# A change to a kernel

A Trainium2 kernel in raw Bass. Each change is traced through the code before it is run; then its result is given, and at the end why.

## The inputs

From the reference program:

~~~python
D_MODEL = 1024
BATCH = 1
SEQ = 256
DEPTH = 1
DEC_BATCH = 8
DEC_SEQ = 4
PAST_LEN = 2048
PAGE_SIZE = 128
HEAD_DIM = 64
N_ATT_HEADS = 12
ATT_WIDTH = N_ATT_HEADS * HEAD_DIM
CONV_GROUPS = 4
CONV_WIDTH = D_MODEL - ATT_WIDTH
CONV_K = 3
DILATION_PATTERNS = ((128, 1), (512, 4), (2048, 16))
WINDOW_MAX = max(w for w, _ in DILATION_PATTERNS)
Q_BLOCK = 128
ROPE_THETA = 10000.0
N_EXPERTS = 32
TOP_K = 4
D_FF = D_MODEL
SWIGLU_ALPHA = 1.702
SWIGLU_LIMIT = 7.0
MOE_BLOCK = 128
NORM_EPS = 1e-6
NEG_INF = -1e30
IN_PROJ_WIDTH = 3 * ATT_WIDTH + 3 * CONV_WIDTH
IN_SPLITS = (ATT_WIDTH, 2 * ATT_WIDTH, 3 * ATT_WIDTH,
             3 * ATT_WIDTH + CONV_WIDTH, 3 * ATT_WIDTH + 2 * CONV_WIDTH)
kernel_name = 'hybrid_dilated_attn_shortconv_moe_step'
_drawn_inputs = setup_inputs
def setup_inputs(seed: int = 0) -> dict:
    key = jax.random.key(seed)
    ks = jax.random.split(key, 32)
    f32 = jnp.float32
    wbuf = min(WINDOW_MAX, PAST_LEN)
    def nrm(k, shape, scale=1.0):
        return jax.random.normal(k, shape, f32) * scale
    L = DEPTH
    return {
        'x_prompt': nrm(ks[0], (BATCH, SEQ, D_MODEL)),
        'x_sample': nrm(ks[1], (DEC_BATCH, DEC_SEQ, D_MODEL)),
        'cache_k': nrm(ks[2], (L, DEC_BATCH, wbuf, N_ATT_HEADS, HEAD_DIM)),
        'cache_v': nrm(ks[3], (L, DEC_BATCH, wbuf, N_ATT_HEADS, HEAD_DIM)),
        'state_conv': nrm(ks[4], (L, DEC_BATCH, CONV_K - 1, CONV_WIDTH)),
        'c_prompt': nrm(ks[5], (BATCH, D_MODEL)),
        'c_sample': nrm(ks[6], (DEC_BATCH, D_MODEL)),
        'w_ada': nrm(ks[7], (L, D_MODEL, 6 * D_MODEL), D_MODEL ** -0.5),
        'b_ada': nrm(ks[8], (L, 6 * D_MODEL), 0.02),
        'g_norm_mix': 1.0 + nrm(ks[9], (L, D_MODEL), 0.02),
        'w_in': nrm(ks[10], (L, D_MODEL, IN_PROJ_WIDTH), D_MODEL ** -0.5),
        'conv_w': nrm(ks[11], (L, CONV_K, CONV_WIDTH), CONV_K ** -0.5),
        'g_attn_out': 1.0 + nrm(ks[12], (L, ATT_WIDTH), 0.02),
        'g_conv_out': 1.0 + nrm(ks[13], (L, CONV_WIDTH), 0.02),
        'w_out': nrm(ks[14], (L, D_MODEL, D_MODEL), D_MODEL ** -0.5),
        'g_norm_ffn': 1.0 + nrm(ks[15], (L, D_MODEL), 0.02),
        'w_router': nrm(ks[16], (L, D_MODEL, N_EXPERTS), D_MODEL ** -0.5),
        'b_router': nrm(ks[17], (L, N_EXPERTS), 0.01),
        'w_gate': nrm(ks[18], (L, N_EXPERTS, D_MODEL, D_FF), D_MODEL ** -0.5),
        'b_gate': nrm(ks[19], (L, N_EXPERTS, D_FF), 0.01),
        'w_up': nrm(ks[20], (L, N_EXPERTS, D_MODEL, D_FF), D_MODEL ** -0.5),
        'b_up': nrm(ks[21], (L, N_EXPERTS, D_FF), 0.01),
        'w_down': nrm(ks[22], (L, N_EXPERTS, D_FF, D_MODEL), D_FF ** -0.5),
        'b_down': nrm(ks[23], (L, N_EXPERTS, D_MODEL), 0.01),
        'g_final': 1.0 + nrm(ks[24], (D_MODEL,), 0.02),
    }
def setup_inputs(seed=0):
    import zlib
    import numpy as np
    out = dict(_drawn_inputs(seed))
    spreads = {}
    factors = {'g_conv_out': 3.043,
     'b_router': 4.713,
     'b_gate': 21.771,
     'b_up': 27.427,
     'b_down': 25.168,
     'g_final': 8.153,
     'g_attn_out': 3.022}
    for name, (base, spread) in spreads.items():
        noise = np.random.default_rng([zlib.crc32(name.encode()), seed]).standard_normal(out[name].shape)
        drawn = base * np.exp(spread * noise) if base else spread * noise
        out[name] = __import__('jax').numpy.asarray(drawn.astype(out[name].dtype))
    for name, factor in factors.items():
        out[name] = (out[name] * factor).astype(out[name].dtype)
    return out
~~~

## The kernel

This version passes the check below. Parts that the changes do not touch are left out, as marked.

~~~python
import math
from contextlib import ExitStack
import concourse.bass as bass
from concourse import mybir
F32 = mybir.dt.float32
I32 = mybir.dt.int32
U32 = mybir.dt.uint32
ALU = mybir.AluOpType
ACT = mybir.ActivationFunctionType
AX = mybir.AxisListType
ds = bass.ds
P = 128
D = 1024
KD = D // P
SEQ = 256
NSEQ = 8
TS = 4
NSAMP = NSEQ * TS
NT = SEQ + NSAMP
HEADS = 12
HD = 64
PAIRS = HEADS // 2
ATT = HEADS * HD
CONV = D - ATT
KA, KC = ATT // P, CONV // P
NIN = 3 * ATT + 3 * CONV
# ... lines 27 to 30 left out
NEG = -1e30
LIMIT = 7.0
ALPHA = 1.702
SCALE = HD ** -0.5
RECENT = 4
# ... lines 36 to 43 stand in the diff
IN_PIECES = NIN // 256
OUT_PIECES = D // 256
FRONT_PIECES = ADA_PIECES + IN_PIECES + OUT_PIECES
EXP_PIECES = 12
EARLY = 8
# ... lines 49 to 55 left out
def program(nc, x_prompt, x_sample, cache_k, cache_v, state_conv, c_prompt, c_sample,
# ... lines 57 to 61 left out
    with ctx:
        def sb(name, shape, dt=F32):
            return ctx.enter_context(nc.sbuf_tensor(name, shape, dt))
        def sem(name):
            return ctx.enter_context(nc.semaphore(name))
        ring = sb("ring", [P, SLOTS, PIECE])
        xT = sb("xT", [P, KD, NT])
        hT = sb("hT", [P, KD, NT])
        NA = (2 * CHUNKS * ATT) + 3 * 3 * ATT + KD * NT
        arena = sb("arena", [P, NA])
        def view(off, *shape):
            n = math.prod(shape)
            a = arena[:, off:off + n]
            if len(shape) == 2:
                a = a.rearrange("p (a b) -> p a b", b=shape[1])
            if len(shape) == 3:
                a = a.rearrange("p (a b c) -> p a b c", b=shape[1], c=shape[2])
            return a
        o_k, o_v = 0, CHUNKS * ATT
        o_z = 2 * CHUNKS * ATT
        o_s = o_z + 9 * ATT
        K = view(o_k, CHUNKS, ATT)
        V = view(o_v, CHUNKS, ATT)
        Z = view(o_z, 3, 3 * ATT)
        scratch = view(o_s, KD, NT)
        xtok = view(o_z, 3, D)
        crow = view(o_z + 3 * D, D)
        csig = view(o_v, D)
        vrows = view(o_z + 4 * D, P)
        srows = view(o_z + 4 * D + P, CONV)
        rstd = view(o_k, NT)
        rstd_c = view(o_k + NT, NT)
        rope1 = view(o_v, ATT)
        rope2 = view(o_v + ATT, ATT)
        BCU = view(o_s, 3 * KC, NT)
        CES = view(o_s + 3 * KC * NT, KC, NSEQ * 6)
        NCS = 2 + 2 * NSEQ
        CO = view(o_s + 3 * KC * NT + KC * NSEQ * 6, KC, NCS)
        COT = view(o_s + 3 * KC * NT + KC * NSEQ * 6 + KC * NCS, CONV)
# ... lines 101 to 108 stand in the diff
        ye = view(o, 3, D)
        brow = [view(o + D * b, D) for b in range(3)]
        o += 3 * D
        gate_rows, up_rows = view(o, D), view(o + D, D)
        o_y = o; o += 2 * D
# ... lines 114 to 143 left out
        xe = view(o_s, KD * NT)
        actT = hT[:, :, :].rearrange("p k n -> p (k n)")
        ytok = view(0, 3, D)
        ident = sb("ident", [P, P])
        ones = sb("ones", [P, P])
        vec = sb("vec", [P, 86])
        mods = sb("mods", [P, 48, 9])
        gs1 = sb("gs1", [P, KD, 9])
        gs2 = sb("gs2", [P, KD, 9])
# ... lines 153 to 163 stand in the diff
        ps = ctx.enter_context(nc.psum_tensor("ps", [P, 8, 512], F32))
        g_mix, g_ffn, g_fin = vec[:, 48:56], vec[:, 56:64], vec[:, 64:72]
        g_cat = vec[:, 72:80]
        taps = vec[:, 80:86]
        piece_in = [sem(f"piece_in{s}") for s in range(SLOTS)]
        pieces_used = sem("pieces_used")
        pe_passed = sem("pe_passed")
        in_rows = sem("in_rows")
        in_x = sem("in_x")
        in_tab = sem("in_tab")
        in_moe = sem("in_moe")
        k_in = [sem(f"k_in{c}") for c in range(CHUNKS)]
        v_in = sem("v_in")
        k_used = sem("k_used")
        v_used = sem("v_used")
        out_kv = sem("out_kv")
        out_end = sem("out_end")
        dve_step = sem("dve_step")
        (vec_T, vec_copied, x_T, x_copied, silu, c_T, c_copied, c_sig,
         ones_set, x_sq, cat_sq, x1_sq, x2_sq, x_ss, att_ss, conv_ss,
         x1_ss, x2_ss, x_std, att_std, conv_std, x1_std, x2_std, h_ready,
         rope_done, qk_samp_T, q_blocks_set, qk_T, qk_copied, conv_rows_T, conv_rows, conv_last,
# ... lines 186 to 189 left out
         bcu_made, bcu_copied, k_stored, conv_stored) = (sem(n) for n in (
            "vec_T", "vec_copied", "x_T", "x_copied", "silu", "c_T", "c_copied", "c_sig",
            "ones_set", "x_sq", "cat_sq", "x1_sq", "x2_sq", "x_ss", "att_ss", "conv_ss",
            "x1_ss", "x2_ss", "x_std", "att_std", "conv_std", "x1_std", "x2_std", "h_ready",
            "rope_done", "qk_samp_T", "q_blocks_set", "qk_T", "qk_copied", "conv_rows_T", "conv_rows", "conv_last",
            "conv_done", "p_scores_made", "p_masked", "p_max", "p_exped", "p_normed", "p_T", "p_T_copied",
            "p_out_made", "p_out_copied", "cat_ready", "x1_ready", "mix_made", "bias_T", "bias_copied", "h2_ready",
            "logits_made", "h2_T", "h2_copied", "selected", "places_made", "gates_T", "acc0_made", "counts_ready",
# ... lines 198 to 208 stand in the diff
        hot_T_made, hot_T_ready = sem("hot_T_made"), sem("hot_T_ready")
        gate_made, up_made, gate_copied, up_copied, gate_T, up_T = (sem(n) for n in (
            "gate_made", "up_made", "gate_copied", "up_copied", "gate_T", "up_T"))
        g_biased, g_clipped, g_sig, u_biased, u_clipped, glu, act_ready = (sem(n) for n in (
            "g_biased", "g_clipped", "g_sig", "u_biased", "u_clipped", "glu", "act_ready"))
        down_made, ye_ready = sem("down_made"), sem("ye_ready")
        comb_made, acc_ready = sem("comb_made"), sem("acc_ready")
        moe_zeros = sem("moe_zeros")
        counts = {}
        def step(ins, signal, by=1):
            ins.then_inc(signal, by)
            counts[signal.name] = counts.get(signal.name, 0) + by
            return counts[signal.name]
# ... lines 222 to 246 left out
        def bank_pair(b, w):
            return ps[:, b:b + 2, :].rearrange("p b c -> p (b c)")[:, 0:w]
        @block.sync
        def _(sp):
# ... lines 251 to 259 left out
            sp.dma_start(srows[0:2 * NSEQ, :], state_conv.rearrange("l b j c -> (l b j) c")).then_inc(in_rows, 16)
            sp.dma_start(ident[:, :], c_ident).then_inc(in_rows, 16)
            sp.dma_start(xtok[:, 0:2, :], x_prompt.rearrange("b (t p) d -> p (b t) d", p=P)).then_inc(in_x, 16)
            sp.dma_start(xtok[0:NSAMP, 2, :], x_sample.rearrange("b t d -> (b t) d")).then_inc(in_x, 16)
            for dst, src in ((rope[:, :, :, :], c_rope), (lcp[:, :], c_lcp), (lcs[:, :], c_lcs), (lcn[:, :, :], c_lcn)):
                sp.dma_start(dst, src).then_inc(in_tab, 16)
# ... lines 266 to 271 left out
            def load_k(s):
                for c in range(CHUNKS):
                    if (not isinstance(s, int) or s > 0) and c < RECENT:
                        sp.wait_ge(k_used, (s - 1) * CHUNKS + (c + 1 if c < RECENT - 1 else CHUNKS))
                    sp.dma_start(K[:, c, :], key_rows(cache_k, s, c)).then_inc(k_in[c], 16)
            def load_v(s):
                if not isinstance(s, int) or s > 0:
                    sp.wait_ge(v_used, s)
                for c in range(CHUNKS):
                    sp.dma_start(V[:, c, :], key_rows(cache_v, s, c)).then_inc(v_in, 16)
# ... lines 282 to 300 left out
            def expert_piece(e, j):
# ... lines 302 to 306 left out
                src = (w_gate, w_up, w_down)[j // 4][0, ds(e, 1), r:r + 256, :]
# ... lines 308 to 311 left out
            with sp.Fori(1, NSEQ) as s:
# ... lines 313 to 316 left out
            with sp.Fori(1, NEXP) as e:
# ... lines 318 to 320 left out
        def _(pool):
            pool.wait_ge(rope_done, 6)
            pool.wait_ge(z_copied, 27)
            zk, zv = Z[:, :, ATT:2 * ATT], Z[:, :, 2 * ATT:3 * ATT]
            pool.dma_start(k_prompt.rearrange("l b (t p) h e -> p (l b t) (h e)", p=P), zk[:, 0:2, :]).then_inc(k_stored, 16)
            pool.dma_start(k_sample.rearrange("l b t h e -> (l b t) (h e)"), zk[0:NSAMP, 2, :]).then_inc(k_stored, 16)
            pool.dma_start(v_prompt.rearrange("l b (t p) h e -> p (l b t) (h e)", p=P), zv[:, 0:2, :]).then_inc(out_kv, 16)
            pool.dma_start(v_sample.rearrange("l b t h e -> (l b t) (h e)"), zv[0:NSAMP, 2, :]).then_inc(out_kv, 16)
            pool.wait_ge(conv_rows, 1)
            pool.dma_start(conv_prompt.rearrange("l b j c -> (l b j) c"), COT[0:2, :]).then_inc(conv_stored, 16)
            pool.dma_start(conv_sample.rearrange("l b j c -> (l b j) c"), COT[2:NCS, :]).then_inc(conv_stored, 16)
# ... lines 332 to 338 stand in the diff
                             (brrow[0:1, :], b_router), (iota, c_iota), (tri, c_tri)):
                pool.dma_start(dst, src).then_inc(in_moe, 16)
            for t, (t0, tn) in enumerate(TOK_TILES):
                pool.wait_ge(y_copied, 2 * (t) + 2)
                dst = y_prompt[0, t0:t0 + P, :] if t < 2 else y_sample.rearrange("b t d -> (b t) d")
                pool.dma_start(dst, ytok[0:tn, t, :]).then_inc(out_end, 16)
            pool.wait_ge(out_end, 16 * 3)
        @block.tensor
        def _(te):
            tr = te.transpose
            def take_wait():
                te.sem_inc(pe_passed, 1)
            def mm(out, a, b, first, last):
                return te.matmul(out, a, b, start=first, stop=last)
            te.wait_ge(in_rows, 16 * 11)
            te.wait_ge(in_x, 32)
            tr(ps[:, 0, 0:86], vrows[0:86, :], ident[0:86, 0:86])
            for c in range(KC):
                last = tr(ps[:, 0, 96 + 16 * c:112 + 16 * c], srows[0:16, c * P:(c + 1) * P], ident[0:16, 0:16])
            step(last, vec_T)
# ... lines 359 to 416 left out
            for hp in range(PAIRS):
                b = 7 if hp % 2 == 0 else 0
                if hp == 1:
                    te.wait_ge(q_blocks_set, 1)
                if hp >= 2:
                    te.wait_ge(qk_copied, hp - 2 + 1)
                for i in range(4):
                    src = Z[:, i % 2, (i // 2) * ATT + hp * P:(i // 2) * ATT + (hp + 1) * P]
# ... lines 425 to 427 left out
            te.wait_ge(qk_copied, PAIRS - 1 + 1)
# ... lines 429 to 431 left out
            def p_scores(h):
                hp, a = h // 2, HD * (h % 2)
# ... lines 434 to 443 left out
            for h in range(HEADS):
                if h + 1 < HEADS:
                    p_scores(h + 1)
                hp, a = h // 2, HD * (h % 2)
# ... lines 448 to 450 left out
                for i in range(3):
                    last = tr(ps[:, 3 + h % 2, i * P:(i + 1) * P], pP[h % 2][:, i * P:(i + 1) * P], ident[:, :])
                step(last, p_T)
# ... lines 454 to 456 left out
                ob = 5 + h % 2
                v0 = 2 * ATT + h * HD
                mm(ps[a:a + HD, ob, 0:P], Z[:, 0, v0:v0 + HD], pPT[h % 2][:, 0:P], True, True)
                for i in range(2):
                    last = mm(ps[a:a + HD, ob, P:2 * P], Z[:, i, v0:v0 + HD],
# ... lines 462 to 537 stand in the diff
            te.wait_ge(cat_ready, KD)
            for c in range(KD):
                n = ADA_PIECES + IN_PIECES + c // 2
                arrived(te, n)
                w = slot_w(n)
# ... lines 543 to 545 left out
                for k in range(KD):
                    last = mm(ps[:, b, 0:NT], w[:, k, (c % 2) * P:(c % 2 + 1) * P], hT[:, k, :], k == 0, k == KD - 1)
                last.then_inc(pieces_used if c % 2 else mix_made, 1)
            te.wait_ge(in_moe, 16 * 7)
            for j in range(2):
                for k in range(KD):
                    last = tr(ps[:, 0, j * 256 + k * 32:j * 256 + (k + 1) * 32], brow[j][0:NEXP, k * P:(k + 1) * P],
                              ident[0:NEXP, 0:NEXP])
            step(last, bias_T)
# ... lines 555 to 605 left out
            def tokens_by_weights(e, x, pieces, b, m, wait_pieces, made, by, wait_x=None):
                w = KD * m
                for k in range(KD):
# ... lines 609 to 614 left out
                    for half in range(parts(m)):
                        wc = min(w, 512)
                        for q in range(P // m):
                            c0 = q * w + half * 512
# ... lines 619 to 679 left out
            def expert(e, first, last):
                n = count(e)
                by_width(te, n, lambda N: gate_up(e, N))
                if not last:
                    n1 = count(e + 1)
                    if not first:
                        te.wait_ge(hot_T_ready, UNITS * e)
                        take_wait()
                    by_width(te, n1, lambda N: gather(e + 1, N))
                by_width(te, n, lambda N: rows_T(e, N, len(slot_tiles(N)) - 1))
                if not last:
                    te.wait_ge(xe_ready, KD * e + 2 * KD)
                    take_wait()
                if not first:
# ... lines 694 to 696 left out
                    take_wait()
                by_width(te, n, lambda N: (hot_T(e, N), down(e, N)))
            expert(0, True, False)
            with te.Fori(1, NEXP - 1) as e:
# ... lines 701 to 706 left out
            for t, (t0, tn) in enumerate(TOK_TILES):
                for j in range(2):
                    for k in range(4):
                        last = tr(ps[0:tn, 1 + 2 * t + j, k * P:(k + 1) * P], hT[:, 4 * j + k, t0:t0 + tn], ident[:, :])
                    step(last, y_T)
        @block.vector
        def _(ve):
            def go(ins, signal=dve_step):
                ve.wait_ge(signal, step(ins, signal))
            def TT(out, a, b, op):
# ... lines 717 to 723 stand in the diff
            go(ve.tensor_copy(cst[:, :], ps[:, 0, 96:128]), vec_copied)
            ve.wait_ge(c_sig, 1)
            go(TT(crow[0:9, :], crow[0:9, :], csig[0:9, :], ALU.mult), silu)
            ve.wait_ge(c_T, 1)
            go(ve.tensor_copy(cT[:, :, :], ps[:, 1, 0:128].rearrange("p (k c) -> p k c", c=16)[:, :, 0:9]), c_copied)
            def recip(r, std):
                ve.wait_ge(std, 1)
                go(ve.reciprocal(r, r))
# ... lines 732 to 735 left out
            go(TT(hT[:, :, :], xT[:, :, :], bc_k(rstd), ALU.mult))
# ... lines 737 to 739 left out
            for gs, g, f in ((gs1, g_mix, 8), (gs2, g_ffn, 32)):
                go(ve.scalar_tensor_tensor(gs[:, :, :], mods[:, f:f + 8, :], 1.0,
                                           g.unsqueeze(2).to_broadcast([P, KD, 9]), ALU.add, ALU.mult))
            def samp(t):
                return t[:, :, SEQ:NT].rearrange("p k (s t) -> p k s t", t=TS)
            def per_seq(m):
                return m.unsqueeze(3).to_broadcast([P, KD, NSEQ, TS])
            def modulate(gs, f, name):
                for k in range(KD):
                    go(ve.tensor_scalar(hT[:, k, 0:SEQ], hT[:, k, 0:SEQ], gs[:, k, 0:1], mods[:, f + k, 0:1],
                                        ALU.mult, ALU.add))
                go(TT(samp(hT), samp(hT), per_seq(gs[:, :, 1:9]), ALU.mult))
                go(TT(samp(hT), samp(hT), per_seq(mods[:, f:f + 8, 1:9]), ALU.add), name)
            modulate(gs1, 0, h_ready)
            ve.wait_ge(in_tab, 16 * 4)
            for part in range(2):
                ve.wait_ge(z_copied, 3 * (3 * part + 2) + 3)
                for t, (t0, tn) in enumerate(TOK_TILES):
                    x = Z[0:tn, t, part * ATT:(part + 1) * ATT].rearrange("p (h e) -> p h e", e=HD)
                    r1 = rope1[0:tn, :].rearrange("p (h e) -> p h e", e=HD)
                    r2 = rope2[0:tn, :].rearrange("p (h e) -> p h e", e=HD)
                    H = HD // 2
                    def table(i, e0, n):
                        return rope[0:tn, t, i, e0:e0 + n].unsqueeze(1).to_broadcast([tn, HEADS, n])
                    go(TT(r1, x, table(0, 0, HD), ALU.mult))
                    go(TT(r2[:, :, 0:H], x[:, :, H:HD], table(1, 0, H), ALU.mult))
# ... lines 766 to 774 stand in the diff
            go(TT(ces[:, :, :, 2:6], samp(BCU[:, 2:4, :]), samp(BCU[:, 4:6, :]), ALU.mult))
            go(TT(BCU[:, 4:6, 0:SEQ], BCU[:, 2:4, 0:SEQ], BCU[:, 4:6, 0:SEQ], ALU.mult))
            go(ve.tensor_copy(CO[:, :, 0:2], BCU[:, 4:6, SEQ - 2:SEQ]))
            go(ve.tensor_copy(CO[:, :, 2:NCS].rearrange("p c (s j) -> p c s j", j=2), ces[:, :, :, 4:6]), conv_last)
            for c in range(KC):
                w = [taps[:, KC * j + c:KC * j + c + 1] for j in range(3)]
                y, cu = hT[:, KA + c, 0:SEQ], BCU[:, 4 + c, 0:SEQ]
                go(ve.tensor_scalar(y, cu, w[2], None, ALU.mult))
                for j in (1, 0):
                    d = 2 - j
                    go(ve.scalar_tensor_tensor(y[:, d:SEQ], cu[:, 0:SEQ - d], w[j], y[:, d:SEQ], ALU.mult, ALU.add))
                y = hT[:, KA + c, SEQ:NT].rearrange("p (s t) -> p s t", t=TS)
                go(ve.tensor_scalar(y, ces[:, c, :, 2:6], w[2], None, ALU.mult))
                for j in (1, 0):
                    go(ve.scalar_tensor_tensor(y, ces[:, c, :, j:j + 4], w[j], y, ALU.mult, ALU.add))
            go(TT(hT[:, KA:KD, :], hT[:, KA:KD, :], BCU[:, 0:2, :], ALU.mult), conv_done)
            blocks = ((0, 128), (128, 256))
            def p_mask(h):
# ... lines 793 to 796 left out
                go(ve.scalar_tensor_tensor(b, ps[:, 1 + h % 2, 0:384], SCALE, lcp[:, :], ALU.mult, ALU.add), p_masked)
                for i, (c0, cn) in enumerate(blocks):
                    go(ve.tensor_reduce(stat[:, 4 * (h % 2) + i:4 * (h % 2) + i + 1], b[:, c0:c0 + cn], AX.X, ALU.max,
                                        negate=True), p_max)
            def p_norm(h):
                b, s = pP[h % 2], stat[:, 4 * (h % 2) + 2:4 * (h % 2) + 4]
                ve.wait_ge(p_exped, 2 * (h) + 2)
                go(ve.reciprocal(s, s))
                for i, (c0, cn) in enumerate(blocks):
                    go(ve.tensor_scalar(b[:, c0:c0 + cn], b[:, c0:c0 + cn], s[:, i:i + 1], None, ALU.mult), p_normed)
            p_mask(0)
            for h in range(HEADS):
                if h + 1 < HEADS:
# ... lines 810 to 854 stand in the diff
            recip(rstd_c, conv_std)
            for k in range(KD):
                go(ve.scalar_tensor_tensor(hT[:, k, :], hT[:, k, :], g_cat[:, k:k + 1],
                                           rstd if k < KA else rstd_c, ALU.mult, ALU.mult), cat_ready)
            def residual(k, src, f, name):
                go(ve.scalar_tensor_tensor(xT[:, k, 0:SEQ], src[:, 0:SEQ], mods[:, f + k, 0:1], xT[:, k, 0:SEQ],
                                           ALU.mult, ALU.add))
                t = tmp32
                go(TT(t.rearrange("p (s t) -> p s t", t=TS), src[:, SEQ:NT].rearrange("p (s t) -> p s t", t=TS),
                      mods[:, f + k, 1:9].unsqueeze(2).to_broadcast([P, NSEQ, TS]), ALU.mult))
                go(TT(xT[:, k, SEQ:NT], xT[:, k, SEQ:NT], t, ALU.add), name)
            tmp32 = gs1[:, 0:4, :].rearrange("p a b -> p (a b)")[:, 0:NSAMP]
# ... lines 867 to 916 left out
            def one_hot_gated(e, N):
                for i, (s0, m) in enumerate(slot_tiles(N)):
# ... lines 919 to 927 left out
                    TT(hg, hg, one(G, e).to_broadcast([P, 3, P]), ALU.mult).then_inc(onehot_g, unit(N))
            def copy_up(e, N, i):
                m = slot_tiles(N)[i][1]
                ve.wait_ge(up_made, UNITS * e + unit(N) * (i + 1))
                ve.tensor_copy(up_rows[:, 0:KD * m], bank_pair(2, KD * m)).then_inc(up_copied, unit(N))
            def swiglu(e, N, i):
# ... lines 934 to 939 left out
                def bias(t, p):
                    t = one(t[:, 4 * p:4 * p + 4, :] if nq == 1 else t, e)
                    return t.rearrange("p (q c) o -> p c q o", q=nq).to_broadcast([P, w // P, nq, m])
                for p in range(parts(m)):
# ... lines 944 to 947 left out
                    TT(r(tg[:, 0:w]), r(ps[:, p, 0:w]), bias(bgT, p), ALU.add).then_inc(g_biased, by)
# ... lines 949 to 951 left out
                    TT(r(tu[:, 0:w]), r(ps[:, 2 + p, 0:w]), bias(buT, p), ALU.add).then_inc(u_biased, by)
# ... lines 953 to 955 left out
                    TT(sg[:, 0:w], sg[:, 0:w], tg[:, 0:w], ALU.mult).then_inc(glu, by)
# ... lines 957 to 992 left out
        def _(se):
            def go(ins, signal):
                se.wait_ge(signal, step(ins, signal))
            def copy(out, in_, signal):
                return step(se.copy(out, in_), signal)
# ... lines 998 to 1027 left out
            for hp in range(PAIRS):
                se.wait_ge(qk_T, hp + 1)
                b = 7 if hp % 2 == 0 else 0
                dst = Z[:, 0:2, :].rearrange("p t (i c) -> p i t c", i=3)[:, 0:2, :, hp * P:(hp + 1) * P]
                copy(dst, ps[:, b, :].rearrange("p (i t c) -> p i t c", i=2, t=2), qk_copied)
            se.wait_ge(conv_rows_T, 1)
            copy(COT[0:NCS, :], ps[0:NCS, 0, 0:CONV], conv_rows)
            blocks = ((0, 128), (128, 256))
            def p_exp(h):
                b = pP[h % 2]
                se.wait_ge(p_max, 2 * (h) + 2)
                for i, (c0, cn) in enumerate(blocks):
                    s = 4 * (h % 2)
                    step(se.activation(b[:, c0:c0 + cn], b[:, c0:c0 + cn], ACT.Exp, bias=stat[:, s + i:s + i + 1],
                                          accum_out=stat[:, s + 2 + i:s + 3 + i]), p_exped)
            p_exp(0)
            for h in range(HEADS):
                if h + 1 < HEADS:
                    p_exp(h + 1)
                hp, a = h // 2, HD * (h % 2)
                se.wait_ge(p_T, h + 1)
# ... lines 1049 to 1086 stand in the diff
            se.wait_ge(x1_ready, KD - 1 + 1)
            squares(xT, x1_sq)
            std(rstd2, 1, D, x1_ss, x1_std)
            se.wait_ge(moe_zeros, 1)
            for i in range(6):
# ... lines 1092 to 1094 left out
                copy(h2tok[0:tn, t, j * 512:(j + 1) * 512], ps[0:tn, 3 + i % 4, :], h2_copied)
            for t, (t0, tn) in enumerate(TOK_TILES):
                se.wait_ge(gates_less_max, t + 1)
                step(se.activation(gates[0:tn, t, :], gates[0:tn, t, :], ACT.Exp, accum_out=gsum[0:tn, t:t + 1]), gates_exp)
            se.wait_ge(places_made, 1)
            copy(GT[0:NEXP, :], ps[0:NEXP, 1, 0:NT], gates_T)
            for c in range(KD):
                se.wait_ge(acc0_made, c + 1)
                copy(acc[:, c, :], ps[:, c % 2, 0:NT], acc_ready)
# ... lines 1104 to 1107 left out
            def copy_x(e, N):
                n = gather_width(N)
                per = 512 // n
                for g in range(0, KD, per):
                    se.wait_ge(gathered, KD * e + g + per)
                    se.copy(xe[:, g * n:(g + per) * n], ps[:, 6 + (g // per) % 2, 0:per * n]).then_inc(xe_ready, per)
            def copy_gate(e, N, i):
                m = slot_tiles(N)[i][1]
                se.wait_ge(gate_made, UNITS * e + unit(N) * (i + 1))
                se.copy(gate_rows[:, 0:KD * m], bank_pair(0, KD * m)).then_inc(gate_copied, unit(N))
# ... lines 1118 to 1124 left out
            def copy_hot(e, N):
                for i, (s0, m) in enumerate(slot_tiles(N)):
                    se.wait_ge(hot_T_made, UNITS * e + unit(N) * (i + 1))
                    for q in range(P // m):
                        r = slice(q * m, (q + 1) * m)
                        se.copy(bd_tile(m, i)[r, q, :], ps[r, 6 + i % 2, 0:NT]).then_inc(hot_T_ready, unit(N) * m // P)
            def copy_y(e, N):
                for i, (s0, m) in enumerate(slot_tiles(N)):
                    se.wait_ge(down_made, UNITS * e + unit(N) * (i + 1))
                    se.copy(ye[:, i, 0:KD * m], bank_pair(4, KD * m)).then_inc(ye_ready, unit(N))
# ... lines 1135 to 1162 left out
_OUTS = [(1, SEQ, D), (NSEQ, TS, D), (1, 1, SEQ, HEADS, HD), (1, 1, SEQ, HEADS, HD), (1, 1, 2, CONV),
         (1, NSEQ, TS, HEADS, HD), (1, NSEQ, TS, HEADS, HD), (1, NSEQ, 2, CONV)]
def constants():
    import numpy as np
    def log_count(dist):
        n = sum(((dist >= 0) & (dist <= w) & (dist % d == 0)).astype(np.int64) for w, d in ((128, 1), (512, 4), (2048, 16)))
        return np.where(n > 0, np.log(np.maximum(n, 1)), NEG).astype(np.float32)
    out = {"c_ident": np.eye(P, dtype=np.float32),
           "c_tri": np.triu(np.ones((P, P), np.float32), 1),
           "c_iota": np.broadcast_to(np.arange(NT, dtype=np.float32), (P, NT))}
    half = HD // 2
    inv = np.float32(10000.0) ** (-np.arange(half, dtype=np.float32) / np.float32(half))
    rope = np.zeros((P, 3, 2, HD), np.float32)
    for t in range(3):
        pos = P * t + np.arange(P) if t < 2 else PAST + np.arange(P) % TS
        ang = pos.astype(np.float32)[:, None] * inv[None, :]
        cos, sin = np.cos(ang), np.sin(ang)
        rope[:, t, 0] = np.concatenate([cos, cos], 1)
        rope[:, t, 1] = np.concatenate([-sin, sin], 1)
# ... lines 1182 to 1193 stand in the diff
    return out
def kernel(**inputs):
    import numpy as np
    import concourse.bacc as bacc
    from concourse.bass_utils import run_bass_kernel_spmd
    nc = bacc.Bacc("TRN2", target_bir_lowering=False, num_devices=1)
    arrays, args = {}, []
    for name, a in [(n, inputs[n]) for n in _INS] + list(constants().items()):
        a = np.ascontiguousarray(a)
# ... lines 1203 to 1209 left out
~~~

## The check

Each version is built for the chip and then run in the instruction-level simulator with its race detector on. The run must end, and the outputs must be finite and agree with the reference within bounds. A version can fail by a data race, a semaphore race, a deadlock, NaN or inf, wrong values, a read of memory that it has not written, or a refusal by the build. The simulator fills memory that was never written with NaN and refuses most reads of bytes that still belong to an earlier tile.

## Change 1, to the kernel above

~~~diff
--- before.py
+++ after.py
@@ -36,8 +36,10 @@
 CHUNKS = RECENT + (PAST - 512) // 16 * 4 // P
 KEYS = CHUNKS * P
 NEWCHUNK = CHUNKS
-ROWS = HEADS * TS
-COLS = PAIRS * 8
+SETS = 4
+HPS = HEADS // SETS
+QR = HPS * TS
+HALF_D = CHUNKS - 2
 SLOTS = 12
 PIECE = KD * 256
 ADA_PIECES = 6 * D // 256
@@ -101,8 +103,11 @@
         pP = [view(o_s + 384 * b, 384) for b in range(2)]
         pPT = [view(o_s + 768 + 384 * b, 384) for b in range(2)]
         KT = [view(o_s + ATT * b, PAIRS, P) for b in range(2)]
-        ST = view(o_s + 2 * ATT, CHUNKS + 1, COLS)
         sP = view(o_z + 2 * 3 * ATT, KEYS + NSAMP)
+        PT = view(o_z, CHUNKS + 1, P)
+        qb = view(o_z + (CHUNKS + 1) * P, 8, 32)
+        o_sb = view(o_z + (CHUNKS + 1) * P + 256, HPS * HD)
+        qb_all = view(o_z + 3 * ATT, NSEQ, 8 * QR)
         o = 0
         h2tok = view(o, 3, D); o += 3 * D
         acc = view(o, KD, NT); o += KD * NT
@@ -153,11 +158,10 @@
         cT = sb("cT", [P, KD, 9])
         rope = sb("rope", [P, 3, 2, HD])
         lcp = sb("lcp", [P, 384])
-        lcs = sb("lcs", [ROWS, KEYS])
-        lcn = sb("lcn", [ROWS, NSEQ, NSAMP])
-        qblk = sb("qblk", [P, PAIRS, NSEQ, 8])
+        lcs = sb("lcs", [P, KEYS])
+        lcn = sb("lcn", [P, NSEQ, NSAMP])
+        qTs = sb("qTs", [P, PAIRS, NSAMP])
         kTs = sb("kTs", [P, PAIRS, NSAMP])
-        PT = sb("PT", [P, CHUNKS + 1, COLS])
         cst = sb("cst", [P, 2 * NSEQ * KC])
         stat = sb("stat", [P, 16])
         eps = sb("eps", [P, 1])
@@ -198,11 +202,10 @@
             "gates_less_max", "gates_exp", "x2_ready", "y_ready", "y_T", "y_copied", "z_made", "z_copied",
             "bcu_made", "bcu_copied", "k_stored", "conv_stored"))
         kt_copied_a, kt_copied_d = sem("kt_copied_a"), sem("kt_copied_d")
-        st_made, st_copied = sem("st_made"), sem("st_copied")
-        s_made, s_masked, s_neg, s_exp, s_sum, s_ready = (sem(n) for n in (
-            "s_made", "s_masked", "s_neg", "s_exp", "s_sum", "s_ready"))
-        pt_made, pt_copied, o_copied = (sem(n) for n in (
-            "pt_made", "pt_copied", "o_copied"))
+        st_made, qb_zero, qb_made, qb_ready, s_made, s_masked, s_neg, s_exp, s_recip = (sem(n) for n in (
+            "st_made", "qb_zero", "qb_made", "qb_ready", "s_made", "s_masked", "s_neg", "s_exp", "s_recip"))
+        pt_made, pt_copied, o_scaled, o_T, o_copied = (sem(n) for n in (
+            "pt_made", "pt_copied", "o_scaled", "o_T", "o_copied"))
         onehot, onehot_g = sem("onehot"), sem("onehot_g")
         hot_copies = sem("hot_copies")
         gathered, xe_ready = sem("gathered"), sem("xe_ready")
@@ -332,7 +335,7 @@
             pool.wait_ge(k_stored, 16 * 2)
             pool.wait_ge(out_kv, 16 * 2)
             pool.wait_ge(conv_stored, 16 * 2)
-            pool.wait_ge(o_copied, 2 * NSEQ)
+            pool.wait_ge(o_copied, 2 * HPS * NSEQ)
             for dst, src in ((brow[0][0:NEXP, :], b_gate[0]), (brow[1][0:NEXP, :], b_up[0]),
                              (brow[2][0:NEXP, :], b_down[0]),
                              (wr, w_router[0].rearrange("(k p) e -> p k e", p=P)),
@@ -462,76 +465,93 @@
                               pPT[h % 2][:, (1 + i) * P:(2 + i) * P], i == 0, i == 1)
                 step(last, p_out_made)
             te.wait_ge(p_out_copied, HEADS)
-            te.wait_ge(conv_rows, 1)
-            te.wait_ge(q_blocks_set, 1)
             def keys_T(s, c):
                 te.wait_ge(k_in[c], 16 * (s + 1))
-                n = CHUNKS * s + c
-                if not isinstance(s, int) or n >= 2:
-                    te.wait_ge(kt_copied_a, n - 1)
-                    te.wait_ge(kt_copied_d, n - 1)
-                b = 2 * KB(c)
+                if c >= 2:
+                    te.wait_ge(kt_copied_a, CHUNKS * s + c - 1)
+                    if c >= 4:
+                        te.wait_ge(kt_copied_d, HALF_D * s + c - 3)
+                elif not isinstance(s, int) or s > 0:
+                    te.wait_ge(kt_copied_a, CHUNKS * s)
+                    te.wait_ge(kt_copied_d, HALF_D * s)
+                b = 2 * (c % 2)
                 for hp in range(PAIRS):
                     last = tr(ps[:, b + hp // 4, (hp % 4) * P:(hp % 4 + 1) * P], K[:, c, hp * P:(hp + 1) * P], ident[:, :])
                 last.then_inc(k_used, 1)
-            def KB(c):
-                return c % 2
-            def q_blocks(s, hp):
-                if isinstance(s, int):
-                    return qblk[:, hp, s, :]
-                return qblk[:, hp, ds(s, 1), :].rearrange("p o c -> p (o c)")
-            def front(s):
+            def scores_of(out, keys):
+                for o in range(2):
+                    for j in range(SETS):
+                        half, jp = divmod(j, 2)
+                        last = mm(out(j), qb[:, 2 * j + o, :], keys(3 * half + jp + o), o == 0, o == 1)
+                return last
+            def scores(s, c):
+                te.wait_ge(kt_copied_a, CHUNKS * s + c + 1)
+                if c >= 2:
+                    te.wait_ge(kt_copied_d, HALF_D * s + c - 1)
+                if c == 0:
+                    te.wait_ge(qb_ready, s + 1)
+                    if not isinstance(s, int) or s > 0:
+                        te.wait_ge(s_masked, 3 * s)
+                    take_wait()
+                b, c0 = 5 + c // 4, (c % 4) * P
+                scores_of(lambda j: ps[32 * j:32 * j + 32, b, c0:c0 + P],
+                          lambda hp: KT[c % 2][:, hp, :]).then_inc(st_made, 1)
+            def scores_new():
+                scores_of(lambda j: ps[32 * j:32 * j + 32, 6, 384:384 + NSAMP],
+                          lambda hp: kTs[:, hp, :]).then_inc(s_made, 1)
+            def probs_T(s):
+                te.wait_ge(s_exp, s + 1)
                 if not isinstance(s, int) or s > 0:
-                    te.wait_ge(st_copied, 2 * s)
-                    te.wait_ge(kt_copied_a, CHUNKS * s)
-                    te.wait_ge(kt_copied_d, CHUNKS * s)
-                for c in range(CHUNKS + 1):
-                    if c < CHUNKS:
-                        keys_T(s, c)
+                    te.wait_ge(o_copied, 2 * HPS * s)
+                take_wait()
+                for c in range(CHUNKS):
+                    tr(ps[:, 4 + 3 * (c // 4), (c % 4) * P:(c % 4 + 1) * P], sP[:, c * P:(c + 1) * P], ident[:, :])
+                tr(ps[0:NSAMP, 7, 384:512], sP[:, KEYS:KEYS + NSAMP], ident[:, :]).then_inc(pt_made, 1)
+            def values(s):
+                te.wait_ge(v_in, 16 * CHUNKS * (s + 1))
+                te.wait_ge(pt_copied, 3 * s + 3)
+                take_wait()
+                w = HPS * HD
+                for c in range(CHUNKS):
+                    for j in range(SETS):
+                        mm(ps[32 * j:32 * j + 32, 4, 0:w], PT[:, c, 32 * j:32 * j + 32],
+                           V[:, c, w * j:w * j + w], c == 0, False)
+                for j in range(SETS):
+                    last = mm(ps[32 * j:32 * j + 32, 4, 0:w], PT[0:NSAMP, CHUNKS, 32 * j:32 * j + 32],
+                              Z[0:NSAMP, 2, 2 * ATT + w * j:2 * ATT + w * j + w], False, True)
+                last.then_inc(v_used, 1)
+            def outputs_T(s):
+                te.wait_ge(o_scaled, s + 1)
+                take_wait()
+                for i in range(HPS):
+                    for a in range(2):
+                        last = mm(ps[a * HD:(a + 1) * HD, 7, i * P:(i + 1) * P], o_sb[:, i * HD:(i + 1) * HD],
+                                  ident[:, :], True, True)
+                last.then_inc(o_T, 1)
+            for c in range(CHUNKS):
+                keys_T(0, c)
+                if c >= 1:
+                    scores(0, c - 1)
+            scores(0, CHUNKS - 1)
+            scores_new()
+            def sequence(s):
+                for c in range(CHUNKS):
+                    keys_T(s + 1, c)
                     if c >= 1:
-                        n = CHUNKS * s + c
-                        te.wait_ge(kt_copied_a, n)
-                        te.wait_ge(kt_copied_d, n)
-                        for hp in range(PAIRS):
-                            last = mm(ps[:, 4, (c - 1) * COLS + 8 * hp:(c - 1) * COLS + 8 * hp + 8],
-                                      KT[KB(c - 1)][:, hp, :], q_blocks(s, hp), True, True)
-                        last.then_inc(st_made, 1)
-                for hp in range(PAIRS):
-                    last = mm(ps[0:NSAMP, 4, CHUNKS * COLS + 8 * hp:CHUNKS * COLS + 8 * hp + 8],
-                              kTs[:, hp, :], q_blocks(s, hp), True, True)
-                last.then_inc(st_made, 1)
-                te.wait_ge(st_copied, 2 * s + 2)
-                if not isinstance(s, int) or s > 0:
-                    te.wait_ge(s_masked, 3 * s)
-                    take_wait()
-                for c in range(CHUNKS):
-                    tr(ps[0:ROWS, 5 + c // 4, (c % 4) * P:(c % 4 + 1) * P], ST[:, c, :], ident[:, :])
-                tr(ps[0:ROWS, 6, 384:416], ST[0:NSAMP, CHUNKS, :], ident[0:NSAMP, 0:NSAMP]).then_inc(s_made, 1)
-            def back(s):
-                te.wait_ge(s_ready, s + 1)
-                if not isinstance(s, int) or s > 0:
-                    te.wait_ge(o_copied, 2 * s)
-                    take_wait()
-                for c in range(CHUNKS):
-                    tr(ps[:, 7, c * COLS:(c + 1) * COLS], sP[0:ROWS, c * P:(c + 1) * P], ident[0:ROWS, 0:ROWS])
-                tr(ps[0:NSAMP, 7, CHUNKS * COLS:(CHUNKS + 1) * COLS], sP[0:ROWS, KEYS:KEYS + NSAMP],
-                   ident[0:ROWS, 0:ROWS]).then_inc(pt_made, 1)
-                te.wait_ge(v_in, 16 * CHUNKS * (s + 1))
-                te.wait_ge(pt_copied, 2 * s + 2)
-                for hp in range(PAIRS):
-                    out = ps[:, 7, 384 + 8 * hp:384 + 8 * hp + 8]
-                    for c in range(CHUNKS):
-                        mm(out, V[:, c, hp * P:(hp + 1) * P], PT[:, c, 8 * hp:8 * hp + 8], c == 0, False)
-                    last = mm(out, Z[0:NSAMP, 2, 2 * ATT + hp * P:2 * ATT + (hp + 1) * P],
-                              PT[0:NSAMP, CHUNKS, 8 * hp:8 * hp + 8], False, True)
-                last.then_inc(v_used, 1)
-            front(0)
-            front(1)
-            back(0)
+                        scores(s + 1, c - 1)
+                    if c == 3:
+                        probs_T(s)
+                    if c == 4:
+                        values(s)
+                scores(s + 1, CHUNKS - 1)
+                scores_new()
+                outputs_T(s)
+            sequence(0)
             with te.Fori(1, NSEQ - 1) as s:
-                front(s + 1)
-                back(s)
-            back(NSEQ - 1)
+                sequence(s)
+            probs_T(NSEQ - 1)
+            values(NSEQ - 1)
+            outputs_T(NSEQ - 1)
             te.wait_ge(cat_sq, KD // 2)
             sumsq(scratch, range(KA), 0, att_ss)
             sumsq(scratch, range(KA, KD), 1, conv_ss)
@@ -717,7 +737,6 @@
                 return ve.tensor_tensor(out, a, b, op)
             go(ve.memset(ones[:, :], 1.0))
             go(ve.memset(eps[:, :], EPS), ones_set)
-            go(ve.memset(qblk[:, :, :, :], 0.0))
             ve.wait_ge(vec_T, 1)
             go(ve.tensor_copy(vec[:, :], ps[:, 0, 0:86]))
             ces = CES.rearrange("p c (s j) -> p c s j", j=6)
@@ -766,9 +785,7 @@
                     go(TT(r2[:, :, H:HD], x[:, :, 0:H], table(1, H, H), ALU.mult))
                     go(TT(x, r1, r2, ALU.add), rope_done)
             ve.wait_ge(qk_samp_T, 1)
-            q6 = ps[:, 0, 0:192].rearrange("p (h s t) -> p h s t", h=PAIRS, t=TS)
-            go(ve.tensor_copy(qblk[0:HD, :, :, 0:TS], q6[0:HD]))
-            go(ve.tensor_copy(qblk[HD:P, :, :, TS:2 * TS], q6[HD:P]))
+            go(ve.tensor_copy(qTs[:, :, :], ps[:, 0, 0:192].rearrange("p (h n) -> p h n", h=PAIRS)))
             go(ve.tensor_copy(kTs[:, :, :], ps[:, 0, 192:384].rearrange("p (h n) -> p h n", h=PAIRS)), q_blocks_set)
             ve.wait_ge(bcu_copied, 6)
             go(ve.tensor_copy(ces[:, :, :, 0:2], cst[:, :].rearrange("p (c s j) -> p c s j", c=KC, j=2)))
@@ -810,45 +827,63 @@
                     p_mask(h + 1)
                 p_norm(h)
             ve.wait_ge(p_out_made, HEADS - 1 + 1)
-            def v_front(s):
-                for c in range(CHUNKS):
-                    ve.wait_ge(k_used, CHUNKS * s + c + 1)
-                    if not isinstance(s, int) or CHUNKS * s + c >= 2:
-                        ve.wait_ge(st_made, st_before(s, c))
-                    ve.tensor_copy(KT[c % 2][:, 4:6, :], ps[:, 2 * (c % 2) + 1, 0:256].rearrange("p (h n) -> p h n", h=2)) \
-                        .then_inc(kt_copied_d, 1)
+            go(ve.memset(qb, 0.0), qb_zero)
+            go(ve.memset(qb_all, 0.0), qb_zero)
+            blocks_all = qb_all.rearrange("p s (b j o r) -> p s b (j o) r", b=2, j=2, o=2)
+            for jp in range(2):
+                for i in range(HPS):
+                    lp, a = divmod(3 * jp + i, 2)
+                    r = slice(a * HD, (a + 1) * HD)
+                    q = qTs[r, :, :].rearrange("p (b k) (s t) -> p b k s t", b=2, t=TS)[:, :, lp, :, :]
+                    step(ve.tensor_copy(blocks_all[r, :, :, 2 * jp + lp - jp, TS * i:TS * i + TS],
+                                        q.rearrange("p b s t -> p s b t")), qb_made)
+            def v_keys(s, c):
+                ve.wait_ge(k_used, CHUNKS * s + c + 1)
+                ve.tensor_copy(KT[c % 2][:, 0:4, :], ps[:, 2 * (c % 2), :].rearrange("p (h n) -> p h n", h=4)) \
+                    .then_inc(kt_copied_d, 1)
+            def v_mask(s):
                 ve.wait_ge(s_made, s + 1)
                 if not isinstance(s, int) or s > 0:
                     ve.wait_ge(pt_made, s)
-                n = s if isinstance(s, int) else ds(s, 1)
                 new = lcn[:, s, :] if isinstance(s, int) else lcn[:, ds(s, 1), :].rearrange("p o n -> p (o n)")
-                for dst, src, tab in ((sP[0:ROWS, 0:512], ps[0:ROWS, 5, :], lcs[:, 0:512]),
-                                      (sP[0:ROWS, 512:KEYS], ps[0:ROWS, 6, 0:KEYS - 512], lcs[:, 512:KEYS]),
-                                      (sP[0:ROWS, KEYS:KEYS + NSAMP], ps[0:ROWS, 6, 384:416], new)):
+                for dst, src, tab in ((sP[:, 0:512], ps[:, 5, :], lcs[:, 0:512]),
+                                      (sP[:, 512:KEYS], ps[:, 6, 0:KEYS - 512], lcs[:, 512:KEYS]),
+                                      (sP[:, KEYS:KEYS + NSAMP], ps[:, 6, 384:416], new)):
                     ve.scalar_tensor_tensor(dst, src, SCALE, tab, ALU.mult, ALU.add).then_inc(s_masked, 1)
                 ve.wait_ge(s_masked, 3 * s + 3)
-                ve.tensor_reduce(stat[0:ROWS, 8:9], sP[0:ROWS, :], AX.X, ALU.max, negate=True).then_inc(s_neg, 1)
-            def st_before(s, c):
-                return (CHUNKS + 1) * s + c - 1 if c >= 2 else (CHUNKS + 1) * s
-            def v_norm(s):
+                ve.tensor_reduce(stat[:, 8:9], sP, AX.X, ALU.max, negate=True).then_inc(s_neg, 1)
+            def v_scale(s):
                 ve.wait_ge(s_exp, s + 1)
-                ve.reciprocal(stat[0:ROWS, 10:11], stat[0:ROWS, 9:10]).then_inc(s_sum, 1)
-                ve.wait_ge(s_sum, s + 1)
-                ve.tensor_scalar(sP[0:ROWS, :], sP[0:ROWS, :], stat[0:ROWS, 10:11], None, ALU.mult).then_inc(s_ready, 1)
-            def v_back(s):
+                ve.reciprocal(stat[:, 10:11], stat[:, 9:10]).then_inc(s_recip, 1)
+                ve.wait_ge(s_recip, s + 1)
                 ve.wait_ge(v_used, s + 1)
-                o = ps[:, 7, 384:432].rearrange("p (h a t) -> p h a t", h=PAIRS, a=2)
-                c = slice(SEQ + 4 * s, SEQ + 4 * s + 4) if isinstance(s, int) else ds(4 * s + SEQ, 4)
-                for a in range(2):
-                    ve.tensor_copy(hT[a * HD:(a + 1) * HD, 0:PAIRS, c], o[a * HD:(a + 1) * HD, :, a, :]).then_inc(o_copied, 1)
-            v_front(0)
-            v_norm(0)
-            with ve.Fori(0, NSEQ - 1) as s:
-                v_front(s + 1)
-                v_norm(s + 1)
-                v_back(s)
-            v_back(NSEQ - 1)
-            ve.wait_ge(o_copied, 2 * NSEQ)
+                ve.tensor_scalar(o_sb, ps[:, 4, 0:HPS * HD], stat[:, 10:11], None, ALU.mult).then_inc(o_scaled, 1)
+            def v_outputs(s):
+                ve.wait_ge(o_T, s + 1)
+                n = slice(SEQ + 4 * s, SEQ + 4 * s + 4) if isinstance(s, int) else ds(4 * s + SEQ, 4)
+                for jp in range(2):
+                    for i in range(HPS):
+                        lp, a = divmod(3 * jp + i, 2)
+                        r = slice(a * HD, (a + 1) * HD)
+                        src = ps[r, 7, i * P:(i + 1) * P].rearrange("p (b j r) -> p b j r", b=2, j=2)
+                        dst = hT[r, 0:PAIRS, n].rearrange("p (b k) t -> p b k t", b=2)
+                        ve.tensor_copy(dst[:, :, lp, :], src[:, :, jp, TS * i:TS * i + TS]).then_inc(o_copied, 1)
+            for c in range(2, CHUNKS):
+                v_keys(0, c)
+            def sequence(s):
+                v_mask(s)
+                for c in range(2, CHUNKS):
+                    v_keys(s + 1, c)
+                    if c == 4:
+                        v_scale(s)
+                v_outputs(s)
+            sequence(0)
+            with ve.Fori(1, NSEQ - 1) as s:
+                sequence(s)
+            v_mask(NSEQ - 1)
+            v_scale(NSEQ - 1)
+            v_outputs(NSEQ - 1)
+            ve.wait_ge(o_copied, 2 * HPS * NSEQ)
             go(ve.memset(bd_all, 0.0))
             go(ve.memset(h2tok[:, 2, :], 0.0), moe_zeros)
             recip(rstd, att_std)
@@ -1049,38 +1084,49 @@
                 copy(pPT[h % 2], ps[:, 3 + h % 2, 0:384], p_T_copied)
                 se.wait_ge(p_out_made, h + 1)
                 copy(hT[a:a + HD, hp, 0:SEQ], ps[a:a + HD, 5 + h % 2, 0:SEQ], p_out_copied)
-            def st_before(s, c):
-                return (CHUNKS + 1) * s + c - 1 if c >= 2 else (CHUNKS + 1) * s
-            def a_front(s):
-                for c in range(CHUNKS):
-                    se.wait_ge(k_used, CHUNKS * s + c + 1)
-                    if not isinstance(s, int) or CHUNKS * s + c >= 2:
-                        se.wait_ge(st_made, st_before(s, c))
-                    se.copy(KT[c % 2][:, 0:4, :], ps[:, 2 * (c % 2), :].rearrange("p (h n) -> p h n", h=4)) \
-                        .then_inc(kt_copied_a, 1)
-                se.wait_ge(st_made, (CHUNKS + 1) * s + CHUNKS + 1)
+            def a_q_blocks(s):
+                if isinstance(s, int):
+                    src = qb_all[:, s, :]
+                else:
+                    src = qb_all[:, ds(s, 1), :].rearrange("p o n -> p (o n)")
                 if not isinstance(s, int) or s > 0:
                     se.wait_ge(s_made, s)
-                se.copy(ST[:, 0:CHUNKS, :], ps[:, 4, 0:CHUNKS * COLS].rearrange("p (c n) -> p c n", n=COLS)) \
-                    .then_inc(st_copied, 1)
-                se.copy(ST[0:NSAMP, CHUNKS, :], ps[0:NSAMP, 4, CHUNKS * COLS:(CHUNKS + 1) * COLS]).then_inc(st_copied, 1)
+                se.copy(qb[:, :, 0:QR], src.rearrange("p (g r) -> p g r", r=QR)).then_inc(qb_ready, 1)
+            def a_keys(s, c):
+                se.wait_ge(k_used, CHUNKS * s + c + 1)
+                b = 2 * (c % 2)
+                if c < 2:
+                    se.copy(KT[c % 2], bank_pair(b, ATT).rearrange("p (h n) -> p h n", n=P)).then_inc(kt_copied_a, 1)
+                else:
+                    se.copy(KT[c % 2][:, 4:6, :], ps[:, b + 1, 0:256].rearrange("p (h n) -> p h n", h=2)) \
+                        .then_inc(kt_copied_a, 1)
             def a_exp(s):
                 se.wait_ge(s_neg, s + 1)
-                se.activation(sP[0:ROWS, :], sP[0:ROWS, :], ACT.Exp, bias=stat[0:ROWS, 8:9],
-                              accum_out=stat[0:ROWS, 9:10]).then_inc(s_exp, 1)
-            def a_back(s):
+                se.activation(sP, sP, ACT.Exp, bias=stat[:, 8:9], accum_out=stat[:, 9:10]).then_inc(s_exp, 1)
+            def a_probs(s):
                 se.wait_ge(pt_made, s + 1)
-                se.copy(PT[:, 0:CHUNKS, :], ps[:, 7, 0:CHUNKS * COLS].rearrange("p (c n) -> p c n", n=COLS)).then_inc(pt_copied, 1)
-                se.copy(PT[0:NSAMP, CHUNKS, :], ps[0:NSAMP, 7, CHUNKS * COLS:(CHUNKS + 1) * COLS]).then_inc(pt_copied, 1)
-            se.wait_ge(conv_stored, 16 * 2)
-            a_front(0)
-            a_exp(0)
-            with se.Fori(0, NSEQ - 1) as s:
-                a_front(s + 1)
-                a_back(s)
-                a_exp(s + 1)
-            a_back(NSEQ - 1)
-            se.wait_ge(o_copied, 2 * NSEQ)
+                se.copy(PT[:, 0:4, :], ps[:, 4, :].rearrange("p (c n) -> p c n", n=P)).then_inc(pt_copied, 1)
+                se.copy(PT[:, 4:CHUNKS, :], ps[:, 7, 0:384].rearrange("p (c n) -> p c n", n=P)).then_inc(pt_copied, 1)
+                se.copy(PT[0:NSAMP, CHUNKS, :], ps[0:NSAMP, 7, 384:512]).then_inc(pt_copied, 1)
+            se.wait_ge(qb_zero, 2)
+            se.wait_ge(qb_made, 2 * HPS)
+            a_q_blocks(0)
+            for c in range(CHUNKS):
+                a_keys(0, c)
+            def sequence(s):
+                a_q_blocks(s + 1)
+                for c in range(CHUNKS):
+                    a_keys(s + 1, c)
+                    if c == 1:
+                        a_exp(s)
+                    if c == 3:
+                        a_probs(s)
+            sequence(0)
+            with se.Fori(1, NSEQ - 1) as s:
+                sequence(s)
+            a_exp(NSEQ - 1)
+            a_probs(NSEQ - 1)
+            se.wait_ge(o_copied, 2 * HPS * NSEQ)
             squares(hT, cat_sq)
             std(rstd, 0, ATT, att_ss, att_std)
             std(rstd_c, 1, CONV, conv_ss, conv_std)
@@ -1182,12 +1228,12 @@
     out["c_rope"] = rope
     q, k = np.arange(P)[:, None], np.arange(P)[None, :]
     out["c_lcp"] = np.concatenate([log_count(q - k), log_count(q + P - k), log_count(q - k)], 1)
-    t = np.arange(ROWS)[:, None] % TS
+    t = np.arange(P)[:, None] % TS
     p = np.arange(P)
     key = [PAST - 512 + c * P + p for c in range(RECENT)] + \
           [((c * P + p) // 4) * 16 + p % 4 for c in range(CHUNKS - RECENT)]
     out["c_lcs"] = log_count(PAST + t - np.concatenate(key)[None, :])
-    new = np.full((ROWS, NSEQ, NSAMP), NEG, np.float32)
+    new = np.full((P, NSEQ, NSAMP), NEG, np.float32)
     for s in range(NSEQ):
         new[:, s, TS * s:TS * s + TS] = log_count(t - np.arange(TS)[None, :])
     out["c_lcn"] = new
~~~

### Trace

1. Hunks in order.
- Constants: SETS=4, HPS=3, QR=12, HALF_D=CHUNKS-2. CHUNKS is 4+1536//16*4//128=7 and KEYS is 896.
- Views: ST goes; PT, qb, o_sb and qb_all become views of Z; sP stays.
- Tensors: lcs and lcn take 128 partitions; qblk and the PT tensor go; qTs arrives.
- Semaphores: st_copied, s_sum and s_ready go; qb_*, s_recip, o_scaled and o_T arrive.
- Pool: its o_copied target becomes 48.
- TensorE: decode is rewritten over banks 0-3 (keys), 5/6 (scores), 4/7 (probabilities) and 4, then 7 (outputs). The waits on conv_rows and q_blocks_set go.
- VectorE: builds qTs and qb_all, copies part of the keys, then masks, scales and copies outputs.
- ScalarE: new copies; `se.wait_ge(conv_stored, 16 * 2)` goes.
- Constants: row counts become P.

2. Offsets, in floats. o_z=10752 and o_s=17664. PT covers o_z+0..1024, qb 1024..1280, o_sb 1280..1472. All lie in tile 0's q/k columns, below V at 1536. qb_all covers o_z+2304..3072, tile 1's q columns. sP is 928 wide in tile 2, also below V. Do these hit live prompt data? `ve.wait_ge(p_out_made, HEADS - 1 + 1)` precedes the memsets of qb and qb_all, and the prompt matmuls on Z's q/k are earlier on TensorE, where matmuls complete in order. The K store had to finish before the unchanged qk_copied copies overwrote the same columns; its deciding wait is in left-out lines.

3. Query blocks. Set j=2*half+jp needs heads 3j..3j+2. Keys `3 * half + jp + o` give pairs 0,1 / 1,2 / 3,4 / 4,5. For jp=1, i=0, `divmod(3,2)` is lp=1, a=1, and block 2*1+1-1=2 means j=1, o=0, which is pair 1: correct. Columns 12..31 stay zero by the memset. ScalarE waits qb_zero 2 and qb_made 6, matching two memsets and six copies.

4. Key banks. For keys_T(0,2) the wait is kt_copied_a>=1, which is chunk 0, copied whole by ScalarE. For keys_T(0,4) it is a>=3 and d>=1, chunk 2 by both engines. For keys_T(1,0), a>=7 and d>=5 finish the sequence; keys_T(7,6) asks a>=54, d>=38, which is chunk 4 of sequence 7. Could a KT copy overwrite operands still being read? keys_T(s,c) follows scores(s,c-2) in the stream, and the Trainium skill's TensorE page says matmuls complete in program order, so k_used covers that read. ScalarE's c=0 rewrite follows VectorE's c=6 write through the d>=5(s+1) wait.

5. Scores. Each of four matmuls writes 32 partitions at 0/32/64/96 of bank 5 or 6. The skill's PSUM page clears bits per bank and quadrant, so the four interleaved two-step groups do not disturb one another. scores(s+1,0) waits s_masked>=3(s+1), so masking has read banks 5 and 6. Bank 6 receives 0:384 and 384:416, exactly what v_mask reads. qb for s+1 is copied after s_made>=s+1 and used after qb_ready>=s+2.

6. Probabilities and outputs. probs_T(s) waits s_exp and o_copied>=6s, freeing bank 7; bank 4 was freed by o_scaled in outputs_T(s-1). values(s) waits pt_copied>=3s+3 before overwriting bank 4. Rows 32j+4i+t meet V columns 192j, so v_outputs picks the diagonal: `(b j r)` gives row 64b+32jp+4i+t, and dst pair 3b+lp agrees. Scaling by 1/sum after the product is equivalent. All 128 rows are written, so o_sb holds no NaN.

7. Hang? Trip s=0: TensorE issues keys_T(1,0), (1,1), then scores(1,0), which needs v_mask(0). ScalarE runs a_keys 0,1, a_exp(0), a_keys 2,3, a_probs(0); probs_T(0) needs only a_exp(0). VectorE runs v_keys 2,3,4, then v_scale(0) needing values(0), which follows keys_T(1,4). keys_T(1,5) needs d>=7, already reached. Middle trips s=1..6 repeat this; the tail performs probs_T, values and outputs for s=7 with v_mask, a_exp, a_probs and v_scale matching. The counts close, o_copied at 48. The K/V load order is left out; values(0) needed sequence 1's keys before the change too, in `front(1)` and `back(0)`.

8. stat column 8 is rewritten by v_mask(s) after pt_made>=s, hence after a_exp(s-1). Column 9 is rewritten by a_exp(s) after s_neg>=s+1, which VectorE issues after v_scale(s-1). No conflict shows here.

9. The removed waits. q_blocks_set was already awaited by TensorE at `if hp == 1`. conv_rows: the bank 0 copy precedes ScalarE's p_out_copied copies, and the PSUM page calls the ScalarE queue strict FIFO; p_out_copied>=12 therefore covers it.

10. conv_stored protected what? COT starts at o_s+6*288+2*48+2*18 = o_s+1860 and ends at o_s+2116. Old ST covered o_s+1536..1920, so it overlapped COT. New KT ends at o_s+1536 and does not. That explains the deletion, but is there a later writer of those bytes?

11. scratch is `view(o_s, KD, NT)`, o_s+0..2304. After o_copied, ScalarE runs `squares(hT, cat_sq)`, and TensorE then reads `sumsq(scratch, range(KA, KD), 1, conv_ss)`, so rows 6 and 7, o_s+1728..2304, are rewritten. They cover all of COT, which both `pool.dma_start(conv_prompt..., COT[0:2, :])` and `pool.dma_start(conv_sample..., COT[2:NCS, :])` read.

12. Does another path order them? GpSimd waits conv_stored, then o_copied, then issues in_moe loads; nothing from it after its conv_stored wait reaches ScalarE before these squares. `se.wait_ge(o_copied, 2 * HPS * NSEQ)` carries VectorE's, TensorE's and the K/V loads' history, none of which shows a conv_stored wait. conv_rows shows only that COT was written. The body of squares is left out, but it is a shared helper also used for xT. Before, the one removed line ordered this. By elapsed time the DMA would have finished, but by semaphores nothing says so.

13. Weighing: the new decode arithmetic, counts and bank reuse hold in every place traced. The fault met first is the unordered pair on o_s+1860..2116: the two COT store DMAs' reads against the scratch writes before cat_sq. The missing order exists on every schedule, though the bytes are unlikely to be damaged. The forecast is a data race; the remaining doubt is an ordering line in unprinted code.

Verdict before the run: it fails with a data race (chance of passing: 19 in 100).

### Result

The version failed with a data race.

~~~text
RaceCondition: Single-core race (core 0)
WRITE(arena) without proper synchronization with prior op READ(arena) that updates out_kv to 16, but this WRITE only waited on out_kv >= 0. The prior op is SDMA packets on SWDGE queue 0 (qPoolDynamic) engines 0,1,2,3,4,5,6,7,8,9,10,11,12,13,14,15 (#2 on engine 0).
Prior Instruction I-298 :  PL DMACopy out=[dt.float32@out_3_set:[[768, 128], [98304, 2], [1, 768]]] in=[dt.float32@arena_set+12288:[[19968, 128], [2304, 2], [1, 768]]] queue=qPoolDynamic mode=Copy oob_is_err=True cce_op=AluOpType.bypass single_packet=False ant_dge_precooked=False  update:S[out_kv]+=16
Current Instruction I-6800 : DVE Memset wait:S[o_copied]>=48 out=[dt.float32@arena_set+10496:[[19968, 128], [1, 2304]]] mode=Const constant=0  update:S[dve_step]++1
~~~

## Trying a fix

Steps 10 to 12 found the removed line but another pair of accesses. Here the prior read is the `v_prompt` store: arena 12288 is o_z 10752 + 1536, two tiles of 768 columns. The current write is `ve.memset(bd_all, 0.0)`, columns 10496 to 12800, so they share 12288 to 12800. It waited on o_copied 48 but on no store. Before the change, `se.wait_ge(conv_stored, 16 * 2)` preceded decode. Those two stores follow `v_prompt` on qPoolDynamic; each engine's increment write comes after its earlier reads, and the count reached the memset through ScalarE, TensorE and VectorE. Restoring the wait before `a_q_blocks(0)` orders both this memset and the COT reads against `squares(hT, cat_sq)`. Later placement would need waits on two engines.

~~~diff
--- before.py
+++ after.py
@@ -1109,4 +1109,5 @@
                 se.copy(PT[:, 4:CHUNKS, :], ps[:, 7, 0:384].rearrange("p (c n) -> p c n", n=P)).then_inc(pt_copied, 1)
                 se.copy(PT[0:NSAMP, CHUNKS, :], ps[0:NSAMP, 7, 384:512]).then_inc(pt_copied, 1)
+            se.wait_ge(conv_stored, 16 * 2)
             se.wait_ge(qb_zero, 2)
             se.wait_ge(qb_made, 2 * HPS)
~~~

ScalarE then raises qb_ready only after both convolution stores; TensorE's scores, s_made and VectorE's memset follow it. No cycle arises: the stores need conv_rows, which ScalarE raises before the prompt attention. No count or space total changes. The order of the `v_prompt` read rests on the ring order that the earlier version likely used as well. A fault after the memset could still be hidden, but the later code is almost unchanged, so passing is likely. Chance of passing: 90 in 100.

The patched version passed the check.

The run confirms that the restored wait orders the reported pair; the COT pair was never reported, and the patched version was not run on a chip. It cures the fault but holds ScalarE's decode from `a_q_blocks(0)`, earlier than needed, so ScalarE's part of decode cannot overlap the stores, as before the change. "Later placement would need waits on two engines" is false: a wait on VectorE before `v_outputs(NSEQ - 1)` would reach ScalarE through o_copied.

## Why change 1 failed

The rule, from the Trainium skill's DMA page, is that the completion semaphore is the ordering a kernel author has. All 16 SWDGE engines post completion writes, each landing only after that engine's earlier reads and writes, so a later store's full count stands in for an earlier store on the same queue.

Before the change, that stand-in was all the printed lines carried to VectorE: `pool.wait_ge(out_kv, 16 * 2)` holds GpSimd alone.

On a chip the hazard is real, but much decode work separates the pair, so actual damage is unclear (not run).

The trace in hindsight. Steps 10 to 12 decided it: they found the deleted conv_stored wait and a later overwrite of a pending store's source. The cause is partly right, because the reported pair is another one.

Step 13 is false in "The fault met first is the unordered pair on o_s+1860..2116": the message names the V store against the `bd_all` memset. Step 2 placed the decode views below V but did not follow V's columns to that memset; `bd_all`'s offset is in left-out lines.

The COT pair rests on the left-out body of squares. Step 2's K store also rested on left-out lines.

To carry over. When a rewrite drops an engine's wait on a DMA store, list every store that the wait covered, earlier ones on that queue included, and check each later writer of their source bytes, on every engine the wait reached through semaphores.
